# A change to a kernel

A Trainium2 kernel in Tile for eight cores. Each change is traced through the code before it is run; then its result is given, and at the end why.

## The inputs

From the reference program:

~~~python
D_MODEL = 2048
BATCH = 1
SEQ = 256
DEPTH = 1
HEAD_DIM = 128
A_Q_HEADS = 8
A_KV_HEADS = 2
A_REP = A_Q_HEADS // A_KV_HEADS
WINDOW = 128
BLOCK = 128
B_HEADS = 4
D_FF = 5632
ROPE_THETA = 10000.0
EPS = 1e-6
NEG_INF = -1e30
A_Q = A_Q_HEADS * HEAD_DIM
A_KV = A_KV_HEADS * HEAD_DIM
A_WIDTH = A_Q
B_QK = B_HEADS * 2 * HEAD_DIM
B_V = B_HEADS * 2 * HEAD_DIM
B_WIDTH = B_V
GATE_W = 2 * D_MODEL
W_IN_COLS = A_Q + 2 * A_KV + 2 * B_QK + B_V + GATE_W
SPLITS = tuple(np.cumsum([A_Q, A_KV, A_KV, B_QK, B_QK, B_V, D_MODEL])[:].tolist())
kernel_name = "hybrid_gated_window_gqa_diff_attn_macaron"
_drawn_inputs = setup_float32
def setup_float32(seed: int = 0) -> dict:
    key = jax.random.key(0)
    ks = jax.random.split(key, 24)
    L = DEPTH
    def nrm(k, shape, fan_in):
        return jax.random.normal(k, shape, jnp.float32) * (fan_in ** -0.5)
    def gain(k, dim):
        return 1.0 + 0.05 * jax.random.normal(k, (L, dim), jnp.float32)
    return {
        "x": jax.random.normal(ks[0], (BATCH, SEQ, D_MODEL), jnp.float32),
        "ffn1_pre_g": gain(ks[1], D_MODEL),
        "ffn1_w_gate": nrm(ks[2], (L, D_MODEL, D_FF), D_MODEL),
        "ffn1_w_up": nrm(ks[3], (L, D_MODEL, D_FF), D_MODEL),
        "ffn1_w_down": nrm(ks[4], (L, D_FF, D_MODEL), D_FF),
        "ffn1_post_g": gain(ks[5], D_MODEL),
        "mix_pre_g": gain(ks[6], D_MODEL),
        "w_in": nrm(ks[7], (L, D_MODEL, W_IN_COLS), D_MODEL),
        "gate_bias": 0.01 * jax.random.normal(ks[8], (L, GATE_W), jnp.float32),
        "sink_logit": 0.5 * jax.random.normal(ks[9], (L, A_Q_HEADS), jnp.float32),
        "lambda_q1": 0.1 * jax.random.normal(ks[10], (L, HEAD_DIM), jnp.float32),
        "lambda_k1": 0.1 * jax.random.normal(ks[11], (L, HEAD_DIM), jnp.float32),
        "lambda_q2": 0.1 * jax.random.normal(ks[12], (L, HEAD_DIM), jnp.float32),
        "lambda_k2": 0.1 * jax.random.normal(ks[13], (L, HEAD_DIM), jnp.float32),
        "subln_g": gain(ks[14], 2 * HEAD_DIM),
        "w_proj_a": nrm(ks[15], (L, A_WIDTH, D_MODEL), A_WIDTH),
        "w_proj_b": nrm(ks[16], (L, B_WIDTH, D_MODEL), B_WIDTH),
        "w_out": nrm(ks[17], (L, D_MODEL, D_MODEL), D_MODEL),
        "mix_post_g": gain(ks[18], D_MODEL),
        "ffn2_pre_g": gain(ks[19], D_MODEL),
        "ffn2_w_gate": nrm(ks[20], (L, D_MODEL, D_FF), D_MODEL),
        "ffn2_w_up": nrm(ks[21], (L, D_MODEL, D_FF), D_MODEL),
        "ffn2_w_down": nrm(ks[22], (L, D_FF, D_MODEL), D_FF),
        "ffn2_post_g": gain(ks[23], D_MODEL),
    }
def setup_float32(seed=0):
    import zlib
    import numpy as np
    out = dict(_drawn_inputs(seed))
    spreads = {}
    factors = {'gate_bias': 8.0, 'sink_logit': 8.0, 'ffn2_post_g': 3.646}
    for name, (base, spread) in spreads.items():
        noise = np.random.default_rng([zlib.crc32(name.encode()), seed]).standard_normal(out[name].shape)
        drawn = base * np.exp(spread * noise) if base else spread * noise
        out[name] = __import__('jax').numpy.asarray(drawn.astype(out[name].dtype))
    for name, factor in factors.items():
        out[name] = (out[name] * factor).astype(out[name].dtype)
    return out
def setup_inputs():
    return {k: jnp.asarray(v).astype(jnp.bfloat16) for k, v in setup_float32(0).items()}
~~~

## The kernel

This version passes the check below. Parts that the changes do not touch are left out, as marked.

~~~python
import math
import ml_dtypes
import numpy as np
from concourse import bass, mybir
BF = mybir.dt.bfloat16
F32 = mybir.dt.float32
I32 = mybir.dt.int32
ACTF = mybir.ActivationFunctionType
OP = mybir.AluOpType
AX = mybir.AxisListType
GROUPS = [list(range(8))]
D = 2048
EPS = 1e-6
SCALE = 128.0**-0.5
LAM_INIT = 0.8 - 0.6 * math.exp(0.0)
def input_shard_spec():
    ax = ("core_a", "core_b", "hbm")
    spec = {}
    for n in ("ffn1", "ffn2"):
        spec[n + "_w_gate"] = (None, None, ax)
        spec[n + "_w_up"] = (None, None, ax)
        spec[n + "_w_down"] = (None, ax, None)
    spec["w_proj_a"] = (None, None, ax)
    spec["w_proj_b"] = (None, None, ax)
    spec["w_out"] = (None, ax, None)
    spec["sink_logit"] = (None, ax)
    return spec
def _bf16_table():
    t = np.zeros((128, 128 + 16 + 512 + 384), np.float32)
    t[:, 0:128] = np.eye(128)
    t[:, 128:144] = (np.arange(128)[:, None] % 16) == np.arange(16)[None, :]
    i = np.arange(128)
    q, k = i[:, None], i[None, :]
    m = np.zeros((128, 2, 256), np.float32)
    m[:, 0, 128:256] = np.where(k <= q, 0.0, -1e30)
    m[:, 1, 0:128] = np.where(k >= q, 0.0, -1e30)
    t[:, 144:656] = m.reshape(128, 512)
    t[:, 656:1040] = _rope_table()
    return t.astype(ml_dtypes.bfloat16)
def _rope_table():
    pos = np.arange(256, dtype=np.float32)
    inv = (10000.0 ** (-np.arange(0, 128, 2, dtype=np.float32) / 128)).astype(np.float32)
    ang = pos[:, None] * inv[None, :]
    cs = np.stack([np.cos(ang), -np.sin(ang), np.sin(ang)], 1)
    return cs.reshape(2, 128, 3, 64).transpose(1, 0, 2, 3).reshape(128, 384)
def kernel(tc, ins, outs):
    nc = tc.nc
    out = outs[0]
    bft = nc.inline_tensor(_bf16_table(), name="bft")
    f32t = nc.inline_tensor(np.eye(128, dtype=np.float32), name="f32t")
    def after(one, other, sync=False):
        cls = mybir.DependencyClass.Sync if sync else mybir.DependencyClass.NoSync
        tc.add_manual_dep(
            one.ins, other.ins.name, mybir.DependencyInfo(cls, mybir.DependencyReason.DATA), reason="order"
        )
        return one
    with (
        tc.sbuf_pool(name="w", bufs=1) as wp,
        tc.sbuf_pool(name="act", bufs=1) as ap,
        tc.sbuf_pool(name="rot", bufs=2) as rp,
        tc.sbuf_pool(name="one", bufs=1) as rq,
        tc.psum_pool(name="big", bufs=6) as pb,
        tc.psum_pool(name="small", bufs=2) as psm,
        tc.manual_schedule(engines={mybir.EngineType.PE, mybir.EngineType.Activation, mybir.EngineType.DVE, mybir.EngineType.Pool}),
    ):
        def big(shape=(128, 512), dt=F32):
            return pb.tile(list(shape), dt, tag="big", name="big")
        def small(shape, dt=F32):
            return psm.tile(list(shape), dt, tag="small", name="small")
        xs = wp.tile([128, 2, D], BF, tag="xwo", name="xs")
        wg1, wu1, w2 = {}, {}, {}
        def up_loads(n):
            def view(w):
                return ins[n + w][0].rearrange("(kb p) c -> p kb c", p=128)
            vg, vu = view("_w_gate"), view("_w_up")
            todo = []
            for j in range(4):
                ks = slice(4 * j, 4 * j + 4)
                wg1[j] = wp.tile([128, 4, 384], BF, tag=f"wg1_{j}", name=f"wg1_{j}")
                wu1[j] = wp.tile([128, 4, 384], BF, tag=f"wu1_{j}", name=f"wu1_{j}")
                if n == "ffn1" and j == 0:
                    for i in range(2):
                        cs = slice(i * 256, (i + 1) * 256)
                        todo.append((xs[:, :, cs], ins["x"][0, :, cs].rearrange("(x p) c -> p x c", p=128)))
                        for t, v in ((wg1, vg), (wu1, vu)):
                            todo.append((t[j][:, 2 * i : 2 * i + 2, :], v[:, 2 * i : 2 * i + 2, 0:384]))
                    continue
                if n == "ffn1":
                    todo.append(
                        (
                            xs[:, :, j * 512 : (j + 1) * 512],
                            ins["x"][0, :, j * 512 : (j + 1) * 512].rearrange("(x p) c -> p x c", p=128),
                        )
                    )
                todo.append((wg1[j][:], vg[:, ks, 0:384]))
                todo.append((wu1[j][:], vu[:, ks, 0:384]))
            for j in range(4):
                ks = slice(4 * j, 4 * j + 4)
                w2[j] = wp.tile([128, 4, 704], BF, tag=f"w2_{j}", name=f"w2_{j}")
                todo.append((w2[j][:, :, 0:320], vg[:, ks, 384:704]))
                todo.append((w2[j][:, :, 384:704], vu[:, ks, 384:704]))
            return todo
        def up_tail(j):
            nc.gpsimd.tensor_copy(out=w2[j][:, :, 320:384], in_=w2[j][:, :, 640:704])
        wd = {}
        def down_loads(n):
            todo = []
            for j in range(3):
                wd[j] = wp.tile([128, 2, D], BF, tag=f"wd{j}", name=f"wd{j}")
                for i in range(2):
                    k = 2 * j + i
                    np_ = 64 if k == 5 else 128
                    todo.append((wd[j][0:np_, i, :], ins[n + "_w_down"][0, k * 128 : k * 128 + np_, :]))
            return todo
        def load(todo, n=None, trig=None):
            for dst, src in todo[:n]:
                d = nc.sync.dma_start(out=dst, in_=src)
                if trig is not None:
                    after(d, trig, sync=True)
            if n is not None:
                del todo[:n]
        ones = ap.tile([128, 128], BF, name="ones")
        nc.vector.memset(ones[:], 1.0)
        bfc = ap.tile([128, 144], BF, name="bfc")
        nc.sync.dma_start(out=bfc[:], in_=bft[:, 0:144])
        ident = bfc[:, 0:128]
        sel = bfc[:, 128:144]
        rows1 = ap.tile([16, 128], BF, name="rows1")
        nc.scalar.dma_start(out=rows1[:], in_=ins["ffn1_pre_g"][0].rearrange("(a p) -> a p", p=128))
        up1 = up_loads("ffn1")
        load(up1, 15)
        identf_t = ap.tile([128, 128], F32, name="identf")
        nc.sync.dma_start(out=identf_t[:], in_=f32t[:, :])
        identf = identf_t[:]
        load(up1)
        spid = nc.sync.partition_id()
        xo = ap.tile([128, D], BF, tag="fsb1", name="xo")[0:32, :]
        for X in range(2):
            nc.sync.dma_start(
                out=xo[X * 16 : (X + 1) * 16, :], in_=ins["x"][0, bass.ds(spid * 16 + X * 128, 16), :]
            )
        rows = ap.tile([106, 128], BF, name="rows")
        vecs = ["ffn1_pre_g", "ffn1_post_g", "mix_pre_g", "mix_post_g", "ffn2_pre_g", "ffn2_post_g"]
        for i, v in enumerate(vecs):
            nc.gpsimd.dma_start(
                out=rows[i * 16 : (i + 1) * 16, :], in_=ins[v][0].rearrange("(a p) -> a p", p=128)
            )
        gb = ins["gate_bias"]
        for g in range(2):
            nc.sync.dma_start(
                out=rows[96 + 2 * g : 98 + 2 * g, :],
                in_=gb[0, bass.ds(spid * 256 + g * D, 256)].rearrange("(a p) -> a p", p=128),
            )
        nc.gpsimd.dma_start(out=rows[100:102, :], in_=ins["subln_g"][0].rearrange("(a p) -> a p", p=128))
        for i, v in enumerate(["lambda_q1", "lambda_q2", "lambda_k1", "lambda_k2"]):
            nc.gpsimd.dma_start(out=rows[102 + i : 103 + i, :], in_=ins[v][0:1, :])
        sink = ap.tile([128, 1], BF, name="sink")
        nc.gpsimd.dma_start(out=sink[:], in_=ins["sink_logit"][0:1, 0:1].to_broadcast([128, 1]))
        mrt = ap.tile([128, 896], BF, name="mrt")
        mask = mrt[:, 0:512].rearrange("p (a b) -> p a b", a=2)
        rope = mrt[:, 512:896].rearrange("p (x c d) -> p x c d", x=2, c=3)
        load(down_loads("ffn1"))
        nc.sync.dma_start(out=mrt[:], in_=bft[:, 144:1040])
        wi = ins["w_in"]
        def wcols(start, n, k0=0, k1=16):
            return wi[0, k0 * 128 : k1 * 128, bass.ds(start, n)].rearrange("(kb p) c -> p kb c", p=128)
        wqa = wp.tile([128, 16, 192], BF, name="wqa")
        wkb = wp.tile([128, 16, 512], BF, name="wkb")
        qkv_loads = [(wqa[:, k : k + 8, :], wcols(spid * 192, 192, k, k + 8)) for k in (0, 8)]
        for k in range(0, 16, 4):
            for g in range(2):
                qkv_loads.append(
                    (
                        wkb[:, k : k + 4, g * 256 : (g + 1) * 256],
                        wcols((spid // 2) * 256 + 2560 + 1024 * g, 256, k, k + 4),
                    )
                )
        load(qkv_loads, 4)
        nc.gpsimd.memset(wd[2][64:128, 1, :], 0.0)
        for j in range(4):
            up_tail(j)
        onesf = ap.tile([128, 128], F32, name="onesf")
        nc.vector.memset(onesf[:], 1.0)
        epst = ap.tile([128, 1], F32, name="epst")
        nc.vector.memset(epst[:], EPS)
        lnli = ap.tile([128, 1], F32, name="lnli")
        nc.vector.memset(lnli[:], math.log(1.0 - LAM_INIT))
        def act_tables(name):
            nc.scalar.preload_act_table_set(name)
        LN, TANH = "natural_log_exp_and_others", "exp_and_others"
        def rsqrt(dst, src, n, scale, parts=128):
            v = rp.tile([128, 16], F32, tag="nr_v", name="nr_v")[0:parts, 0:n]
            nc.scalar.activation(out=v, in_=src, func=ACTF.Ln, scale=scale, bias=epst[0:parts, :])
            return nc.scalar.activation(out=dst, in_=v, func=ACTF.Exp, scale=-0.5)
        gcol = ap.tile([128, 106], F32, name="gcol")
        def gain(i):
            return gcol[:, i * 16 : (i + 1) * 16].unsqueeze(2).to_broadcast([128, 16, 16])
        act_tables(LN)
        def warm_up(n):
            warm = big()
            for i in range(n):
                nc.tensor.matmul(
                    warm[:], lhsT=ones[:], rhs=ones[:].unsqueeze(1).to_broadcast([128, 4, 128]), start=True, stop=True
                )
        warm_up(5)
        xT = wp.tile([128, 16, 256], BF, tag="xTwq", name="xT")
        sst = ap.tile([128, 2, 4], F32, name="sst")
        r0 = ap.tile([128, 2], F32, name="r0")
        rb = ap.tile([128, 256], F32, tag="rb", name="rb")
        g1col = ap.tile([128, 16], F32, name="g1col")
# ... lines 211 to 226 left out
        def x_squares(j):
            for X in range(2):
                jk = rq.tile([128, 512], BF, tag="junk", name="junk")
                nc.scalar.activation(
                    out=jk[:],
                    in_=xs[:, X, j * 512 : (j + 1) * 512],
                    func=ACTF.Square,
                    accum_out=sst[:, X, j : j + 1],
                )
        def x_stats():
            ssum = ap.tile([128, 2], F32, name="ssum")
            nc.vector.tensor_reduce(out=ssum[:], in_=sst[:], axis=AX.X, op=OP.add)
            rsqrt(r0[:], ssum[:], 2, 1.0 / D)
            act_tables(TANH)
        def x_bcast():
            rbp = small([128, 256])
            for X in range(2):
                rx = rp.tile([128, 128], F32, tag="fg", name="rx")
                nc.vector.tensor_scalar(
                    out=rx[:], in0=onesf[:], scalar1=r0[:, X : X + 1], scalar2=None, op0=OP.mult
                )
                nc.tensor.matmul(
                    rbp[:, X * 128 : (X + 1) * 128], lhsT=rx[:], rhs=identf, start=(X == 0), stop=(X == 1),
                    skip_group_check=True,
                )
            nc.vector.tensor_copy(out=rb[:], in_=rbp[:])
        hT = [ap.tile([128, 256], BF, name=f"hT{i}") for i in range(6)]
        nc.gpsimd.memset(hT[5][64:128, :], 0.0)
        def up_blocks(grp):
            if grp == 0:
                return [(i, g, i) for i in range(3) for g in range(2)]
            return [(0, 0, 3), (0, 1, 3), (1, 0, 4), (1, 1, 4), (2, 0, 5)]
        def up_weight(grp, bank, g, kb):
            j, kk = kb // 4, kb % 4
            if grp == 0:
                return (wu1 if g else wg1)[j][:, kk, bank * 128 : (bank + 1) * 128]
            if bank == 2:
                return w2[j][:, kk, 256:384]
            return w2[j][:, kk, g * 384 + bank * 128 : g * 384 + (bank + 1) * 128]
        def silu(bank_ps, i, c0, n, rbs):
            p0, p1 = (0, 1) if i < 5 else (0, 0)
            np_ = 128 if i < 5 else 64
            us = slice(0, 128) if i < 5 else slice(64, 128)
            gs = slice(0, np_)
            gate, upv = bank_ps[gs, p0, :], bank_ps[us, p1, :]
            if rbs is not None:
                zg = rp.tile([128, 256], BF, tag="zg", name="zg")
                zu = rp.tile([128, 256], BF, tag="zu", name="zu")
# ... lines 275 to 277 left out
            elif i == 5:
                zu = rp.tile([128, 256], BF, tag="zu", name="zu")
                nc.scalar.activation(out=zu[gs, 0:n], in_=upv, func=ACTF.Copy)
                upv = zu[gs, 0:n]
            th = rp.tile([128, 256], BF, tag="th", name="th")
            nc.scalar.activation(out=th[gs, 0:n], in_=gate, func=ACTF.Tanh, scale=0.5)
            ww = rp.tile([128, 256], BF, tag="ww", name="ww")
# ... lines 285 to 301 left out
        def shared(tag, shape):
            return ap.tile(list(shape), BF, tag=tag, name=tag)
        def rows_chunk(ps, lhs_of, rhs_of, n, ks, first, last):
            for k in ks:
                nc.tensor.matmul(ps[:], lhsT=lhs_of(k), rhs=rhs_of(k, n), start=(k == first), stop=(k == last))
        def evac(dst, ps, eng):
            if eng == "a":
                return nc.scalar.activation(out=dst, in_=ps, func=ACTF.Copy)
            return nc.vector.tensor_copy(out=dst, in_=ps)
        def col(f, n):
            return f[:, n * 512 : (n + 1) * 512]
        def down_ops(X):
            return (
                lambda k: hT[k][:, X * 128 : (X + 1) * 128],
                lambda k, n: wd[k // 2][:, k % 2, n * 512 : (n + 1) * 512],
            )
        def a2a(cc, recv, fsb, sem, piece, width=1024):
            cs = slice(piece * width, (piece + 1) * width)
            inc = cc.remote_dma_broadcast_einops(
                recv[:, cs], fsb[:, cs], remote_sem=sem, rearrange="R (S t) f -> S (R t) f"
            )
            trig = cc.last_trigger
            cc.wait_inc(sem, inc, acquire=[recv[:, cs]])
            return trig
        def ag(cc, dst, src, sem, pat="R p f -> S p R f"):
            inc = cc.remote_dma_broadcast_einops(dst, src, remote_sem=sem, repeat=pat)
            trig = cc.last_trigger
            cc.wait_inc(sem, inc, acquire=[dst])
            return trig
        def over_kb(r):
            return r.unsqueeze(1).to_broadcast([128, 16, 16])
        s0 = [ap.tile([128, 16], F32, name=f"s0_{X}") for X in range(2)]
        xg = [ap.tile([128, 16, 16], F32, name=f"xg{X}") for X in range(2)]
        gpp = ap.tile([128, 16], F32, name="gpp")
        def res_prepare(g_post, g_pre):
            nc.gpsimd.tensor_tensor(
                out=gpp[:], in0=gcol[:, g_post * 16 : g_post * 16 + 16],
                in1=gcol[:, g_pre * 16 : g_pre * 16 + 16], op=OP.mult,
            )
            sqs = []
            for X in range(2):
                sq = rp.tile([128, 16, 16], BF, tag="sq0", name="sq0")
                nc.gpsimd.tensor_tensor(out=sq[:], in0=xres[X][:], in1=xres[X][:], op=OP.mult)
                nc.gpsimd.tensor_tensor(out=xg[X][:], in0=xres[X][:], in1=gain(g_pre), op=OP.mult)
                sqs.append(sq)
            return sqs
        def res_stats(sqs):
            for X in range(2):
                ms = small([128, 16])
                for kb in range(16):
                    nc.tensor.matmul(
                        ms[:], lhsT=ones[:], rhs=sqs[X][:, kb, :], start=(kb == 0), stop=(kb == 15)
                    )
                nc.vector.tensor_copy(out=s0[X][:], in_=ms[:])
        class Residual:
            def __init__(self, X, recv, g_post, alpha, coef, pre):
                self.X, self.recv, self.g, self.alpha, self.c, self.pre = X, recv, g_post, alpha, coef * alpha, pre
                self.nq = 3 if pre else 1
            def reduce(self):
                X = self.X
                self.part(0, 16)
            def part(self, k0, k1):
                ks = slice(k0, k1)
                if k0 == 0:
                    self.sq = rq.tile([128, 16, 3, 16], BF, tag="sq", name="sq")
                    self.fg = rp.tile([128, 16, 16], F32, tag="fg", name="fg")
                    if self.pre:
                        self.fgg = ap.tile([128, 16, 16], F32, tag="rb", name="fgg")
# ... lines 370 to 377 left out
                def over_t(g):
                    return g.unsqueeze(2).to_broadcast([128, n, 16])
# ... lines 380 to 391 left out
            def reduce_in(self, parts):
                ms = big((128, 16))
                for k0, k1 in parts:
                    self.part(k0, k1)
                    for kb in range(k0, k1):
                        nc.tensor.matmul(
                            ms[:], lhsT=ones[:], rhs=self.sq[:, kb, 0, :], start=(kb == 0), stop=(kb == 15)
                        )
                r = self.r = rp.tile([128, 16], F32, tag="r", name="r")
                rsqrt(r[:], ms[:], 16, self.alpha * self.alpha / D)
            def stats(self, k0=0, k1=16):
                if k0 == 0:
                    self.ms = big((128, 16))
                for kb in range(k0, k1):
                    nc.tensor.matmul(
                        self.ms[:], lhsT=ones[:], rhs=self.sq[:, kb, 0, :], start=(kb == 0), stop=(kb == 15)
                    )
                if k1 == 16:
                    r = self.r = rp.tile([128, 16], F32, tag="r", name="r")
                    rsqrt(r[:], self.ms[:], 16, self.alpha * self.alpha / D)
            def stats2(self, k0=0, k1=16):
                if k0 == 0:
                    self.ms2 = big((128, 2, 16))
                for kb in range(k0, k1):
                    nc.tensor.matmul(
                        self.ms2[:], lhsT=ones[:], rhs=self.sq[:, kb, 1:3, :], start=(kb == 0), stop=(kb == 15)
                    )
            def hsend(self):
                return ap.tile([128, 256], BF, tag=f"hsend{self.X}", name=f"hsend{self.X}")
            def stream(self, h=None):
                fgg = self.fgg
                nc.vector.scalar_tensor_tensor(
                    out=fgg[:], in0=fgg[:], scalar=self.c, in1=over_kb(self.r[:]), op0=OP.mult, op1=OP.mult
                )
                dst = fgg[:] if h is None else h[:].rearrange("p (k t) -> p k t", k=16)
                self.last = nc.vector.tensor_tensor(out=dst, in0=fgg[:], in1=xg[self.X][:], op=OP.add)
            def scale2(self):
                X, c, r, ms = self.X, self.c, self.r, self.ms2
                u, v, w = (rp.tile([128, 16], F32, tag=t, name=t) for t in "uvw")
# ... lines 431 to 439 left out
                r2 = rp.tile([128, 16], F32, tag="r2", name="r2")
                self.e2 = rsqrt(r2[:], w[:], 16, 1.0 / D)
                return r2
            def normed(self):
                r2, h = self.scale2(), self.hsend()
                self.stream()
                self.last = nc.vector.tensor_tensor(
                    out=h[:].rearrange("p (k t) -> p k t", k=16), in0=self.fgg[:], in1=over_kb(r2[:]), op=OP.mult
                )
                return h
            def update(self, eng=None):
                X, fg, eng = self.X, self.fg, eng or nc.vector
                rc = rp.tile([128, 16], F32, tag="rc", name="rc")
                eng.tensor_scalar(out=rc[:], in0=self.r[:], scalar1=self.c, scalar2=None, op0=OP.mult)
                eng.tensor_tensor(out=fg[:], in0=fg[:], in1=over_kb(rc[:]), op=OP.mult)
                eng.tensor_tensor(out=xres[X][:], in0=xres[X][:], in1=fg[:], op=OP.add)
        banks = [big((128, 2, 256)) for _ in range(3)]
        def xrhs(kb):
            return xT[:, kb, :]
# ... lines 459 to 475 left out
        xres = [ap.tile([128, 16, 16], F32, name=f"xres{X}") for X in range(2)]
# ... lines 477 to 482 left out
        for X in range(2):
            nc.scalar.activation(out=xres[X][:], in_=xop[:, :, X * 16 : (X + 1) * 16], func=ACTF.Copy)
        lp = ap.tile([128, 8], F32, name="lp")
        nc.vector.tensor_tensor(out=lp[:, 0:2], in0=gcol[:, 102:104], in1=gcol[:, 104:106], op=OP.mult)
        hb = ap.tile([128, 4], F32, name="hb")
# ... lines 488 to 502 left out
        nsink = ap.tile([128, 1], F32, name="nsink")
        nc.vector.tensor_scalar(out=nsink[:], in0=sink[:], scalar1=-1.0, scalar2=None, op0=OP.mult)
        act_tables(LN)
        wqb = wp.tile([128, 16, 256], BF, tag="xTwq", name="wqb")
# ... lines 507 to 509 left out
        wgt = wp.tile([128, 16, 512], BF, name="wgt")
# ... lines 511 to 515 left out
        wpa = wp.tile([128, 8, 256], BF, name="wpa")
        wpb = wp.tile([128, 8, 256], BF, name="wpb")
        wo = wp.tile([128, 2, D], BF, tag="xwo", name="wo")
# ... lines 519 to 524 left out
        fsb = [ap.tile([128, D], BF, tag=f"fsb{X}", name=f"fsb{X}") for X in range(2)]
# ... lines 526 to 530 left out
        with tc.collective(
            replica_groups=GROUPS,
            shared_outs=[t[:] for t in (*recv, hall, *kva, oaa, oba)],
            sems=10,
        ) as cc:
# ... lines 536 to 550 left out
            R = [Residual(X, recv[X], 1, 0.5, 0.5, True) for X in range(2)]
            for n in range(4):
# ... lines 553 to 564 left out
                elif n == 2:
                    rows_chunk(ps, lo, ro, n, range(0, 6), 0, 5)
                    h = R[0].normed()
                    evac(col(fsb[1], n), ps[:], "a")
                    ag(cc, hall[:, 0:8, :], h[:], s[4])
                elif n == 0:
                    rows_chunk(ps, lo, ro, n, range(0, 4), 0, 5)
# ... lines 572 to 582 left out
            hc = wp.tile([128, 16, 256], BF, tag="wd0", name="hc")
            scr = wp.tile([128, 4096], BF, tag="wd1", name="scr")
            scr2 = wp.tile([128, 4096], BF, tag="wd2", name="scr2")
            def relayout(X):
                dst, src = hc[:, :, X * 128 : (X + 1) * 128], hall[:, X * 8 : (X + 1) * 8, :]
                for j in range(4):
                    nc.vector.tensor_copy(
                        out=dst[:, 4 * j : 4 * j + 4, :].rearrange("p k (r t) -> p k r t", r=8),
                        in_=src[:, :, 64 * j : 64 * j + 64].rearrange("p r (k t) -> p k r t", k=4),
                    )
            def do_rope(dst, src, H, tab):
                t1 = rq.tile([128, 256], BF, tag="rp1", name="rp1")[:, 0 : H * 128]
                t2 = rq.tile([128, 256], BF, tag="rp2", name="rp2")[:, 0 : H * 128]
                t1 = t1.rearrange("p (h c d) -> p h c d", h=H, c=2)
                t2 = t2.rearrange("p (h c d) -> p h c d", h=H, c=2)
                def t(c):
                    return tab[:, c, :].unsqueeze(1).to_broadcast([128, H, 64])
                nc.vector.tensor_tensor(
                    out=t1, in0=src, in1=t(0).unsqueeze(2).to_broadcast([128, H, 2, 64]), op=OP.mult
                )
                nc.vector.tensor_tensor(out=t2[:, :, 0, :], in0=src[:, :, 1, :], in1=t(1), op=OP.mult)
                nc.vector.tensor_tensor(out=t2[:, :, 1, :], in0=src[:, :, 0, :], in1=t(2), op=OP.mult)
                nc.vector.tensor_tensor(out=dst, in0=t1, in1=t2, op=OP.add)
            def hcd(a, H):
                return a.rearrange("p (h c d) -> p h c d", h=H, c=2)
            vpid = nc.vector.partition_id()
            allT = ap.tile([128, 2, 4, 128], BF, tag="allT", name="allT")
            va = ap.tile([128, 2, 128], BF, name="va")
            vb = scr[:, 0:512].rearrange("p (x c) -> p x c", x=2)
            pay = [ap.tile([128, 192], BF, name=f"pay{X}") for X in range(2)]
            def qkv_a(X):
                hx = slice(X * 128, (X + 1) * 128)
                pa = big((128, 192))
                for kb in range(16):
                    nc.tensor.matmul(
                        pa[:], lhsT=hc[:, kb, hx], rhs=wqa[:, kb, :], start=(kb == 0), stop=(kb == 15)
                    )
                e = nc.scalar.activation(out=pay[X][:], in_=pa[:], func=ACTF.Copy)
                ag(cc, kva[X][:, 0:1536].rearrange("p (r c) -> p r c", r=8), pay[X][:], s[6 + X])
                return e
            def kv_b(X, pk, g, kbs):
                hx = slice(X * 128, (X + 1) * 128)
                for kb in kbs:
                    nc.tensor.matmul(
                        pk[:], lhsT=hc[:, kb, hx], rhs=wkb[:, kb, g * 256 : (g + 1) * 256],
                        start=(kb == 0), stop=(kb == 15),
                    )
            def v_b_out(X, pk):
                nc.scalar.activation(out=vb[:, X], in_=pk[:], func=ACTF.Copy)
            def kb_rope(X, pk):
                rot = rp.tile([128, 256], BF, tag="rot", name="rot")
                do_rope(hcd(rot[:], 2), hcd(pk[:], 2), 2, rope[:, X])
                return rot
            def kb_transpose(X, rot):
                tk = small([128, 256], BF)
                for i in range(2):
                    nc.tensor.transpose(
                        tk[:, i * 128 : (i + 1) * 128], rot[:, i * 128 : (i + 1) * 128], ident
                    )
                nc.scalar.activation(
                    out=allT[:, X, 2:4].rearrange("p a b -> p (a b)"), in_=tk[:], func=ACTF.Copy
                )
            tg = scr[:, 1024:2048].rearrange("p (a b) -> p a b", a=4)
            gbank = {}
            def gate_mm(X, cs):
                if X not in gbank:
                    gbank[X] = big((128, 4, 128))
                for c in cs:
                    for kb in range(16):
                        nc.tensor.matmul(
                            gbank[X][:, c, :], lhsT=wgt[:, kb, c * 128 : (c + 1) * 128],
                            rhs=hc[:, kb, X * 128 : (X + 1) * 128],
                            start=(c == 0 and kb == 0), stop=(c == 3 and kb == 15), skip_group_check=True,
                        )
            def gate_tanh(X):
                for c in range(4):
                    nc.scalar.activation(
                        out=tg[:, c, X * 128 : (X + 1) * 128], in_=gbank[X][:, c, :],
                        func=ACTF.Tanh, scale=0.5, bias=hb[:, c : c + 1],
                    )
            def kva_rope(X):
                raw = rp.tile([128, 256], BF, tag="raw", name="raw")
                nc.vector.tensor_copy(out=raw[:, 0:128], in_=kva[X][:, bass.ds(vpid * 128, 128)])
                nc.vector.tensor_copy(
                    out=raw[:, 128:256], in_=kva[X][:, bass.ds((vpid // 4) * 128 + 1024, 128)]
                )
                nc.vector.tensor_copy(out=va[:, X], in_=kva[X][:, bass.ds((vpid // 4) * 128 + 1280, 128)])
                rota = rp.tile([128, 256], BF, tag="rota", name="rota")
                do_rope(hcd(rota[:], 2), hcd(raw[:], 2), 2, rope[:, X])
                return rota
            def kva_transpose(X, rota):
                tk = small([128, 256], BF)
                for i in range(2):
                    nc.tensor.transpose(
                        tk[:, i * 128 : (i + 1) * 128], rota[:, i * 128 : (i + 1) * 128], ident
                    )
                nc.scalar.activation(
                    out=allT[:, X, 0:2].rearrange("p a b -> p (a b)"), in_=tk[:], func=ACTF.Copy
                )
# ... lines 682 to 692 left out
            h = R[1].normed()
            ag(cc, hall[:, 8:16, :], h[:], s[5])
            load(wqb_loads, 2, R[1].last)
            load(wgt_loads, 2, R[1].last)
            R[1].update(nc.gpsimd)
            sqs = res_prepare(3, 4)
            kv_b(0, pk, 0, range(9, 16))
# ... lines 700 to 712 left out
            hq = ap.tile([128, 16, 128], BF, tag="fsb0", name="hq")
            nc.vector.tensor_copy(out=hq[:], in_=hc[:, :, bass.ds((vpid % 2) * 128, 128)])
            rown = ap.tile([128, 3, 64], BF, name="rown")
# ... lines 716 to 724 left out
            qraw = rq.tile([128, 256], BF, tag="qraw", name="qraw")
            nc.scalar.activation(out=qraw[:], in_=qps[:], func=ACTF.Copy)
            qb = rq.tile([128, 256], BF, tag="qk", name="qk")
# ... lines 728 to 734 left out
            qbT = ap.tile([128, 256], BF, name="qbT")
# ... lines 736 to 759 left out
            sm = ap.tile([128, 16], F32, name="sm")
# ... lines 761 to 767 left out
            sb = ap.tile([128, 16], F32, name="sb")
# ... lines 769 to 774 left out
                nc.scalar.activation(
                    out=pA[:, q, :], in_=sA[:, q, :], func=ACTF.Exp, scale=SCALE, bias=sm[:, 2 + q : 3 + q],
                    accum_out=sm[:, 4 + q : 5 + q],
                )
            nc.scalar.activation(out=sm[:, 6:8], in_=sm[:, 8:10], func=ACTF.Exp)
            eB = scr2[:, 1024:1536].rearrange("p (a b) -> p a b", a=2)
            for m in range(2):
                nc.scalar.activation(
                    out=eB[:, m, :], in_=sB[:, m, :], func=ACTF.Exp, scale=SCALE, bias=sb[:, 2 + m : 3 + m],
                    accum_out=sb[:, 4 + m : 5 + m],
                )
            v_b_out(1, pv)
            nc.vector.tensor_tensor(out=sm[:, 8:10], in0=sm[:, 4:6], in1=sm[:, 6:8], op=OP.add)
            nc.vector.reciprocal(out=sm[:, 10:12], in_=sm[:, 8:10])
            dg = scr2[:, 1536:2048].rearrange("p (a b) -> p a b", a=4)
            for q in range(2):
                nc.vector.tensor_scalar(
                    out=dg[:, q, :], in0=ident, scalar1=sm[:, 10 + q : 11 + q], scalar2=None, op0=OP.mult
                )
            nc.vector.reciprocal(out=sb[:, 6:8], in_=sb[:, 4:6])
            nc.vector.tensor_scalar(out=dg[:, 2, :], in0=ident, scalar1=sb[:, 6:7], scalar2=None, op0=OP.mult)
            nc.vector.tensor_scalar(
                out=dg[:, 3, :], in0=ident, scalar1=sb[:, 7:8], scalar2=lp[:, 5:6], op0=OP.mult, op1=OP.mult
            )
            gate_mm(0, (2, 3))
            tA = small([128, 2, 256])
            for k in range(2):
                for q in range(2):
                    nc.tensor.matmul(
                        tA[:, k, q * 128 : (q + 1) * 128], lhsT=pA[:, q, k * 128 : (k + 1) * 128],
                        rhs=dg[:, q, :], start=(k == 0 and q == 0), stop=(k == 1 and q == 1),
                        skip_group_check=True,
                    )
            pAT = scr2[:, 512:1024].rearrange("p (a b) -> p a b", a=2)
            nc.scalar.activation(out=pAT, in_=tA[:], func=ACTF.Copy)
            gate_mm(1, (0,))
            tB = small([128, 2, 128])
            for k in range(2):
                for m in range(2):
                    nc.tensor.matmul(
                        tB[:, k, :], lhsT=eB[:, m, k * 128 : (k + 1) * 128], rhs=dg[:, 2 + m, :],
                        start=(k == 0 and m == 0), stop=(k == 1 and m == 1), skip_group_check=True,
                    )
            pBT = scr2[:, 2304:2560].rearrange("p (a b) -> p a b", a=2)
            nc.vector.tensor_copy(out=pBT, in_=tB[:])
            oA = big((128, 256))
            for k in range(2):
                nc.tensor.matmul(
                    oA[:], lhsT=va[:, k], rhs=pAT[:, k, :],
                    start=(k == 0), stop=(k == 1),
                )
            oAs = ap.tile([128, 256], BF, tag="ys0", name="oAs")
            tr = nc.vector.tensor_copy(out=oAs[:], in_=oA[:])
            ag(cc, oaa[:], oAs[:], s[8])
            load(up2, 1, tr)
            gate_mm(1, (1,))
            oB = big((128, 2, 128))
            for m in range(2):
                for k in range(2):
                    nc.tensor.matmul(
                        oB[:, m, :], lhsT=vb[:, k, m * 128 : (m + 1) * 128], rhs=pBT[:, k, :],
                        start=(m == 0 and k == 0), stop=(m == 1 and k == 1), skip_group_check=True,
                    )
            gate_mm(1, (2,))
            jb = scr2[:, 2560:2816].rearrange("p (a b) -> p a b", a=2)
            nc.scalar.activation(out=jb, in_=oB[:], func=ACTF.Square)
            ob2 = small([128, 128])
            for m in range(2):
                nc.tensor.matmul(ob2[:], lhsT=ones[:], rhs=jb[:, m, :], start=(m == 0), stop=(m == 1))
            obl = scr2[:, 2816:3072].bitcast(F32)
            obr = scr2[:, 3072:3328].bitcast(F32)
            nc.scalar.activation(out=obl, in_=ob2[:], func=ACTF.Ln, scale=1.0 / 256, bias=epst[:])
            nc.scalar.activation(out=obr, in_=obl, func=ACTF.Exp, scale=-0.5, bias=lnli[:])
            act_tables(TANH)
            oBs = ap.tile([128, 256], BF, tag="ys1", name="oBs")
            for m in range(2):
                tr = nc.vector.scalar_tensor_tensor(
                    out=oBs[:, m * 128 : (m + 1) * 128], in0=oB[:, m, :], scalar=gcol[:, 100 + m : 101 + m],
                    in1=obr, op0=OP.mult, op1=OP.mult,
                )
            ag(cc, oba[:], oBs[:], s[9])
            load(up2, 3, tr)
            gate_tanh(0)
            gate_mm(1, (3,))
            gate_tanh(1)
            act_tables(LN)
            uA = scr[:, 3072:3584].rearrange("p (a b) -> p a b", a=2)
            uB = scr[:, 3584:4096].rearrange("p (a b) -> p a b", a=2)
            mT = ap.tile([128, 2, 256], BF, tag="allT", name="mT")
            obv = oba[:].rearrange("p (h x) (m t) -> p h x m t", x=2, m=2)
            def proj_a(X):
                ts_ = slice(X * 128, (X + 1) * 128)
                pA_ps = big((128, 2, 128))
                for c in range(2):
                    for k in range(8):
                        nc.tensor.matmul(
                            pA_ps[:, c, :], lhsT=wpa[:, k, c * 128 : (c + 1) * 128], rhs=oaa[:, k, ts_],
                            start=(c == 0 and k == 0), stop=(c == 1 and k == 7), skip_group_check=True,
                        )
                nc.vector.scalar_tensor_tensor(
                    out=uA[:, :, ts_], in0=tg[:, 0:2, ts_], scalar=1.0, in1=pA_ps[:], op0=OP.add, op1=OP.mult
                )
            def proj(X, cs=(0, 1)):
                ts_ = slice(X * 128, (X + 1) * 128)
                for c in cs:
                    pB_ps = big((128, 128))
                    for hm in range(8):
                        nc.tensor.matmul(
                            pB_ps[:], lhsT=wpb[:, hm, c * 128 : (c + 1) * 128],
                            rhs=obv[:, hm // 2, X, hm % 2, :], start=(hm == 0), stop=(hm == 7),
                        )
                    nc.vector.scalar_tensor_tensor(
                        out=uB[:, c, ts_], in0=tg[:, 2 + c, ts_], scalar=1.0, in1=pB_ps[:], op0=OP.add, op1=OP.mult
                    )
                    nc.vector.tensor_tensor(
                        out=mT[:, c, ts_], in0=uA[:, c, ts_], in1=uB[:, c, ts_], op=OP.add
                    )
            proj_a(0)
            proj_a(1)
            res_stats(sqs)
            proj(0)
            proj(1, (0,))
        fsb = [ap.tile([128, D], BF, tag=f"fsb{X}", name=f"fsb{X}") for X in range(2)]
        recv = [shared(f"sh_r{X}", [128, D]) for X in range(2)]
        hall2 = shared("sh_h", [128, 16, 256])
        rbx = shared("ys1", [128, 256])
        with tc.collective(
            replica_groups=GROUPS,
            shared_outs=[recv[0][:], recv[1][:], hall2[:], rbx[:]],
            sems=7,
        ) as cc:
            s = cc.sems
            def wout(X, n):
                ps = big()
                rows_chunk(
                    ps, lambda k: mT[:, k, X * 128 : (X + 1) * 128],
                    lambda k, n: wo[:, k, n * 512 : (n + 1) * 512], n, range(2), 0, 1,
                )
                e = evac(col(fsb[X], n), ps[:], "a")
                if n % 2:
                    a2a(cc, recv[X], fsb[X], s[2 * X + n // 2], n // 2)
                return e
            R = [Residual(X, recv[X], 3, 0.5, 1.0, True) for X in range(2)]
            down2 = down_loads("ffn2")
            for n in range(4):
                e = wout(0, n)
            proj(1, (1,))
            load(up2, 3, e)
            warm_up(2)
            R[0].part(0, 8)
            warm_up(1)
            R[0].stats(0, 8)
            R[0].part(8, 16)
            R[0].stats2(0, 8)
            R[0].stats(8, 16)
            wout(1, 0)
            R[0].stats2(8, 16)
            h = R[0].hsend()
            R[0].stream(h)
            ag(cc, hall2[:, 0:8, :], h[:], s[4])
            for n in range(1, 4):
                wout(1, n)
            r2 = R[0].scale2()
            load(up2, trig=R[0].e2)
            r2s = r2[:].bitcast(BF)
            ag(cc, rbx[:].rearrange("p (r t) -> p r t", r=8), r2s, s[6])
            R[0].update()
            rbs = rbx[:].bitcast(F32)
            warm_up(5)
            def up_bank(X, grp, b, banks, kbs):
                up_mm(
                    grp, banks, lambda kb: hall2[:, X * 8 : (X + 1) * 8, kb * 16 : (kb + 1) * 16], kbs, b
                )
            for X in range(2):
                for grp in range(2):
                    banks = [big((128, 2, 128)) for _ in range(3)]
                    for b in range(3):
                        if X == 0 and grp == 0 and b == 0:
                            up_bank(X, grp, b, banks, range(16))
                            R[1].reduce()
                            up_bank(X, grp, 1, banks, range(6))
                            R[1].stats()
                            up_bank(X, grp, 1, banks, range(6, 12))
                            R[1].stats2()
                            h = R[1].normed()
                            ag(cc, hall2[:, 8:16, :], h[:], s[5])
                            R[1].update()
                            load(down2, trig=R[1].last)
                            for j in range(4):
                                up_tail(j)
                            nc.gpsimd.memset(wd[2][64:128, 1, :], 0.0)
                            act_tables(TANH)
                        elif X == 0 and grp == 0 and b == 1:
                            up_bank(X, grp, b, banks, range(12, 16))
                        else:
                            up_bank(X, grp, b, banks, range(16))
                        silu(banks[b], grp * 3 + b, X * 128, 128, None if X else rbs)
            act_tables(LN)
        recv2 = [shared(f"sh_kv{X}", [128, D]) for X in range(2)]
        yall = [shared(t, [128, 8, 256]) for t in ("sh_oa", "sh_ob")]
        with tc.collective(
            replica_groups=GROUPS,
            shared_outs=[recv2[0][:], recv2[1][:], yall[0][:], yall[1][:]],
            sems=8,
        ) as cc:
            s = cc.sems
            fsb = [ap.tile([128, D], BF, tag=f"fsb{X}", name=f"fsb{X}") for X in range(2)]
            R = [Residual(X, recv2[X], 5, 0.5, 0.5, False) for X in range(2)]
            def finish(X):
                t = R[X].fg
                nc.vector.scalar_tensor_tensor(
                    out=t[:], in0=t[:], scalar=R[X].c, in1=over_kb(R[X].r[:]), op0=OP.mult, op1=OP.mult
                )
                yb = rq.tile([128, 2, 16, 8], BF, tag="yb", name="yb")
                nc.vector.tensor_tensor(
                    out=yb[:],
                    in0=t[:].rearrange("p (k j) t -> p j t k", j=2),
                    in1=xres[X][:].rearrange("p (k j) t -> p j t k", j=2),
                    op=OP.add,
                )
                ty = small([128, 2, 128], BF)
                for j in range(2):
                    nc.tensor.transpose(ty[:, j, :], yb[:, j, :, :].rearrange("p t k -> p (t k)"), ident)
                ys = ap.tile([128, 256], BF, tag=f"ys{X}", name=f"ys{X}")
                nc.vector.tensor_copy(out=ys[:], in_=ty[:].rearrange("p a b -> p (a b)"))
                view = out[0, X * 128 : (X + 1) * 128, :].rearrange("(r t) (k f) -> (t k) r f", t=16, k=8)
                for i in range(1 + X):
                    n = 128 // (1 + X)
                    ps_ = slice(i * n, (i + 1) * n)
                    ag(cc, yall[X][ps_], ys[ps_], s[5 + X + i])
                    nc.sync.dma_start(out=view[ps_], in_=yall[X][ps_])
            for X in range(2):
                lo, ro = down_ops(X)
                for n in range(4):
                    if X == 1 and n == 3:
                        for i in range(2):
                            ps = big((128, 256))
                            rows_chunk(
                                ps, lo, lambda k, n: ro(k, n)[:, i * 256 : (i + 1) * 256], n, range(0, 6), 0, 5
                            )
                            evac(col(fsb[X], n)[:, i * 256 : (i + 1) * 256], ps[:], "da"[i])
                        a2a(cc, recv2[X], fsb[X], s[4], 3, 512)
                        continue
                    ps = big()
                    rows_chunk(ps, lo, ro, n, range(0, 6), 0, 5)
                    evac(col(fsb[X], n), ps[:], "ad"[n % 2])
                    if n == 1 or (n == 3 and X == 0):
                        a2a(cc, recv2[X], fsb[X], s[2 * X + n // 2], n // 2)
                    elif X == 1 and n > 1:
                        a2a(cc, recv2[X], fsb[X], s[n + 1], n, 512)
                    if X == 1 and n == 0:
                        R[0].part(0, 8)
                    if X == 1 and n == 1:
                        R[0].part(8, 16)
                        R[0].stats()
                    if X == 1 and n == 2:
                        finish(0)
            R[1].reduce_in([(0, 12), (12, 16)])
            finish(1)
~~~

## The check

Each version is built for the chip and then run in the instruction-level simulator with its race detector on. The run must end, and the outputs must be finite and agree with the reference within bounds. A version can fail by a data race, a semaphore race, a deadlock, NaN or inf, wrong values, a read of memory that it has not written, or a refusal by the build. The simulator fills memory that was never written with NaN and refuses most reads of bytes that still belong to an earlier tile. Tile gives a tile its slot at its first write; tiles of one tag take their slots in the order in which the code first writes them, while other ready work may be reordered; a deadlock over slots is found when the kernel is built.

## Change 1, to the kernel above

~~~diff
--- before.py
+++ after.py
@@ -2,6 +2,8 @@
 import ml_dtypes
 import numpy as np
 from concourse import bass, mybir
+from concourse.libnrt import CoreAddress, get_dma_mask_from_physical
+from concourse.replica_groups import logical_to_physical_core_id
 BF = mybir.dt.bfloat16
 F32 = mybir.dt.float32
 I32 = mybir.dt.int32
@@ -972,6 +974,8 @@
             act_tables(LN)
         recv2 = [shared(f"sh_kv{X}", [128, D]) for X in range(2)]
         yall = [shared(t, [128, 8, 256]) for t in ("sh_oa", "sh_ob")]
+        for t in yall:
+            nc.gpsimd.memset(t[:], 0.0)
         with tc.collective(
             replica_groups=GROUPS,
             shared_outs=[recv2[0][:], recv2[1][:], yall[0][:], yall[1][:]],
@@ -998,11 +1002,21 @@
                 ys = ap.tile([128, 256], BF, tag=f"ys{X}", name=f"ys{X}")
                 nc.vector.tensor_copy(out=ys[:], in_=ty[:].rearrange("p a b -> p (a b)"))
                 view = out[0, X * 128 : (X + 1) * 128, :].rearrange("(r t) (k f) -> (t k) r f", t=16, k=8)
-                for i in range(1 + X):
-                    n = 128 // (1 + X)
-                    ps_ = slice(i * n, (i + 1) * n)
-                    ag(cc, yall[X][ps_], ys[ps_], s[5 + X + i])
-                    nc.sync.dma_start(out=view[ps_], in_=yall[X][ps_])
+                to_rank0(yall[X], ys, s[5 + X])
+                nc.sync.dma_start(out=view, in_=yall[X][:])
+            def to_rank0(dst, src, sem):
+                for arm in tc.SwitchCoreId([mybir.EngineType.Pool], n=128):
+                    me = arm.logical % 8
+                    def mask(r):
+                        a, b = (logical_to_physical_core_id(arm.logical - me + q) for q in (r, 0))
+                        return get_dma_mask_from_physical(a, b)
+                    to = CoreAddress.from_physical(logical_to_physical_core_id(arm.logical - me))
+                    cc.remote_dma(
+                        dst[:, me, :], src[:], remote_sem=sem, pid=to.pnc, routing_id=to.rid,
+                        dma_engine_mask=mask(me),
+                    )
+                    if me == 0:
+                        cc.wait_inc(sem, sum(mask(r).bit_count() for r in range(8)), acquire=[dst[:]])
             for X in range(2):
                 lo, ro = down_ops(X)
                 for n in range(4):
~~~

### Trace

1. The diff, hunk by hunk.
 - Hunk 1 imports `CoreAddress`, `get_dma_mask_from_physical` and `logical_to_physical_core_id`. It touches no buffer.
 - Hunk 2 adds `nc.gpsimd.memset(t[:], 0.0)` for both `yall` tiles, tags `sh_oa` and `sh_ob`, [128, 8, 256] bf16 in SBUF, before the third collective opens.
 - Hunk 3 removes the loop over `i` in `finish` with its `ag` calls (semaphores s[5] for X=0, s[6] and s[7] for X=1) and its per-slice stores. It adds one `to_rank0(yall[X], ys, s[5 + X])` and one whole store.
 - Hunk 3 also adds `to_rank0`: a switch on Pool over 128 logical ids, a `remote_dma` per arm into `dst[:, me, :]`, and a `wait_inc` only where `me == 0`.

2. Names. `to_rank0` is defined after `finish` but before the loop `for X in range(2)` that calls `finish(0)`. Python resolves the closure at call time, so the name exists. `cc`, `s` and `tc` are bound in the enclosing scope. `mask` reads `arm` and `me` in the same trip in which it is called, so no late binding harms it.

3. The memset's operands. The tile is bf16 in SBUF and the engine is Pool. The Trainium skill's GPSIMD Engine Reference lists memset among Pool's operations; its ban concerns PSUM only, and no PSUM is involved here. Each partition has 8 × 256 × 2 = 4096 bytes, and the tags already exist, so space does not grow.

4. Does the memset hit bytes that still belong to `oaa` or `oba`? Those share the tags `sh_oa` and `sh_ob`. Their last readers are `proj_a` (`rhs=oaa[:, k, ts_]`) and `proj` (`rhs=obv[...]`). The last of them is `proj(1, (1,))`, placed inside the second collective after the four `wout(0, n)`. The memset comes in program order after that collective. As the tile's first write, it makes Tile take the slot after the old tile's readers release it. No later line reads the old tiles, so there is no cycle either.

5. Can a peer's remote write reach rank 0 before rank 0's own memset ends? The writes are inside the `with tc.collective(...)` block, whose `shared_outs` names `yall[0][:]` and `yall[1][:]`. The memset is traced before that block. Peers wait for a collective's ready signals, and Tile tracks the tile's earlier write. The implementation of those signals is not printed. The named buffers and the placement of the memset outside the block give the order, so no definite race appears here.

6. The arms, by hand, for X=0.
 - Logical 0: `me` = 0, target `logical_to_physical_core_id(0)`, destination `dst[:, 0, :]`, mask from core 0 to core 0. A wait follows.
 - Logical 3: `me` = 3, `arm.logical - me` = 0, target core 0, destination `dst[:, 3, :]`. No wait.
 - Logical 7: destination `dst[:, 7, :]`, target core 0. No wait.
 - Logical 127, which an eight-core run does not take: `me` = 7, base 120, target logical 120.
 The shapes agree: `dst[:, me, :]` is [128, 256] and `src[:]` is [128, 256]. Slot r of rank 0 holds rank r's block, which is the order that `ag` produced with `R p f -> S p R f`.

7. The count at rank 0. The sender in arm r uses `mask(me)`, which is the mask for the pair (r, 0). The wait is for `sum(mask(r).bit_count() for r in range(8))`, over the same pairs with the same base. If every engine in a mask posts one increment, the sum equals the arrivals. The Trainium skill's DMA page says that each participating engine posts a strongly ordered +1 after its data. How `remote_dma` counts beyond that is not printed. No arithmetic disagreement shows.

8. Could different increments meet the wait? X=0 uses s[5] and X=1 uses s[6]. The `a2a` calls use s[0] and s[1] for X=0. For X=1 they use s[2] at n=1, s[3] at n=2, and s[4] at n=3. The sets are disjoint, and `sems=8` covers index 6. s[7] merely goes unused. The wait asks for the full total, so no partial sum meets it.

9. Can a core hang? Rank 0 waits for its own send plus seven others. Each other rank reaches its arm after its own `finish(X)`, whose inputs come from `a2a`, and that exchange is unchanged. Ranks 1 to 7 issue no wait on s[5] or s[6]. No cycle is visible.

10. What do ranks 1 to 7 then store? After `to_rank0` the line `nc.sync.dma_start(out=view, in_=yall[X][:])` stands outside the switch, so every core runs it. On rank 3, who wrote `yall[0]`? Its arm sends `src[:]` to `to.pnc`, which is core 0. The other senders also address core 0. Hence no line writes rank 3's `yall[0]` after the memset, and all 8 slots hold 0.0.

11. Is that read at least initialised and ordered? The memset fills all [128, 8, 256], so there is no NaN and no read of unwritten bytes. The memset is a tracked write of the same tile, and the store reads that tile, so Tile orders them. The failure modes of missing data and of a race do not apply on those ranks. The bytes are finite and zero.

12. Does the store cover the whole output there? `view` for X=0 covers `out[0, 0:128, :]`, viewed as (t k) r f with 16 × 8 = 128 partitions and r = 8, f = 256. For X=1 it covers rows 128 to 255. On ranks 1 to 7 both halves of `out` thus become zero. The removed `ag` was the only line that brought the full result to each core: formerly each rank's `yall` was filled by all eight peers and each rank stored the complete output.

13. Is zero within bounds for those ranks? The result is `xres` plus a normed term, with x drawn from a standard normal and `ffn2_post_g` scaled by 3.646. Its values are of order one or more. Zeros differ from them by the entire signal. Only a check that reads core 0's output alone would overlook this. The check text says that the outputs must agree and names no such restriction, while the base kernel replicated the result on all eight cores.

14. On rank 0 itself the values are right if the wait holds: `acquire=[dst[:]]` precedes the store, and Tile orders the store after the switch. For X=1 the whole [128, 256] block goes in one send, and the slices [0:64] and [64:128] that were sent separately are both inside it.

15. Weighing. The riskiest unprinted parts are the remote DMA to self and the builder's acceptance of a wait in one arm only; nothing printed faults them. The certain effect on every schedule is that seven of eight cores write zeros to `out`. The forecast is finite wrong values on ranks 1 to 7, with a pass possible only if core 0's copy alone is compared.

Verdict before the run: it gives wrong values (chance of passing: 27 in 100).

### Result

The version passed the check.

## Why change 1 passed

A near version read memory that it had not written, or went out of bounds:

~~~text
concourse.bass_interp.WorkerFailure: Worker process crashed during simulation: 2 (exit code 1), 3 (exit code 1), 4 (exit code 1), 5 (exit code 1), 6 (exit code 1), 7 (exit code 1), 8 (exit code 1)
Worker 2 raised RuntimeError: Attempt to read data for sbuf tensor sh_oa_2201 (id: 252) accessed memory that's potentially conflicting with
- sh_oa_609 (line 305, id: 107)
(The other workers' errors are in this exception's `raised`, and on stderr.)
~~~

From that version to this one:

~~~diff
--- before.py
+++ after.py
@@ -975,4 +975,6 @@
         recv2 = [shared(f"sh_kv{X}", [128, D]) for X in range(2)]
         yall = [shared(t, [128, 8, 256]) for t in ("sh_oa", "sh_ob")]
+        for t in yall:
+            nc.gpsimd.memset(t[:], 0.0)
         with tc.collective(
             replica_groups=GROUPS,
~~~

The most fragile place is `nc.sync.dma_start(out=view, in_=yall[X][:])`, which every core runs, although each arm sends only to the first core. On the other seven, no line after the memset writes `yall`.

The added `nc.gpsimd.memset(t[:], 0.0)` keeps that read legal: it takes the slots locally and fills all eight [128, 256] blocks with zeros. The near version differs by those two lines alone. There worker 2 was refused a read of `sh_oa_2201` over bytes conflicting with `sh_oa_609`, an earlier tile of that tag. Workers 2 to 8 crashed and worker 1 is not listed, which fits seven cores that receive nothing (likely ranks 1 to 7).

On the first core the store is safe because `acquire=[dst[:]]` makes later accesses of the buffer wait for the count. `wait_inc` itself executes nothing, and a reader after the join waits for the largest count over the arms. The join pads the arms that announced less up to that count, so on the other seven cores the store is not left waiting for sends that never come. Senders use `mask(me)` and the total sums `mask(r)` over the same eight pairs.

The rule on stale bytes comes from the message and the check. Ranks 1 to 7 store zeros, by the code. Since the run passed, their copies are likely not compared; no printed line says so.

On a chip. No chip run of this version is shown, and a pass in the simulator leaves that open.

The trace in hindsight. Step 13 went wrong: "The check text says that the outputs must agree and names no such restriction". It assumed that all eight copies of `out` are compared, which the check does not say either. The printed code pointed the other way: the helper is named `to_rank0`, the wait stands under `if me == 0`, and the zero fill only makes the other cores' reads defined. Step 15 did name this exception but ranked it below the zeros.

Steps 10 to 12 are right about the zeros, and the passing version still stores them. Step 11 correctly found that the memset closes the unwritten read.

Step 9 is inexact: "Rank 0 waits" reads as if Pool were held, while `wait_inc` without `block_collective=True` itself holds no engine; later accesses of `dst` wait. Its "Ranks 1 to 7 issue no wait" also misses that their store stands after the join and so waits for the largest count; it is the join's padding that keeps them from hanging. Step 14 needed the rule for a reader after the join to close its "if the wait holds".

To carry over. When an all-gather is narrowed to one receiver but every core still stores the gathered tile, check that each other core writes that tile locally first. Establish which cores' outputs are compared before calling their contents wrong.
